# A change to a kernel

A Trainium2 kernel in Tile. Each change is traced through the code before it is run; then its result is given, and at the end why.

## The inputs

From the reference program:

~~~python
D_MODEL = 1024
BATCH = 1
SEQ = 256
DEPTH = 2
GRID_W = 64
CTX_LEN = 256
N_MIXERS = 3
D_FF = 4 * D_MODEL
DEEPNORM_ALPHA = (2 * DEPTH) ** 0.25
DEEPNORM_BETA = (8 * DEPTH) ** -0.25
LN_EPS = 1e-5
RMS_EPS = 1e-6
GLA_HEADS = 4
GLA_DK = D_MODEL // 2
GLA_DV = D_MODEL
GLA_HK = GLA_DK // GLA_HEADS
GLA_HV = GLA_DV // GLA_HEADS
GLA_RANK = 16
GLA_GATE_NORM = 16.0
GLA_CHUNK = 64
GLA_IN = 2 * GLA_DK + 2 * GLA_DV + 2 * GLA_RANK
SSD_DI = 2 * D_MODEL
SSD_HEADDIM = 64
SSD_HEADS = SSD_DI // SSD_HEADDIM
SSD_GROUPS = 8
SSD_REP = SSD_HEADS // SSD_GROUPS
SSD_STATE = 128
SSD_CONV = 5
SSD_CHUNK = 64
SSD_GN = SSD_GROUPS * SSD_STATE
SSD_CONV_DIM = SSD_DI + 2 * SSD_GN
SSD_IN = SSD_DI + SSD_CONV_DIM + 2 * SSD_HEADS
HY_ORDER = 2
HY_SHORT = 3
HY_EMB = 33
HY_FW = 64
HY_DECAY_TARGET = 1e-2
HY_FAST_DECAY = 0.3
HY_SLOW_DECAY = 1.5
HY_FILTER_GAIN = 0.05
HEAD_DIM = 64
ROPE_BASE = 10000.0
EPS = 1e-6
NEG_INF = -1e30
Q_BLOCK = 128
NA_HEADS = 8
NA_WIN_R = 8
NA_WIN_C = 16
def setup_inputs(seed=0):
    out = dict(first_inputs(seed))
    for name, value in second_inputs(seed + 1).items():
        if name != "x":
            out[name + "_2"] = value
    return out
def setup_inputs(seed=0):
    import zlib
    import numpy as np
    out = dict(_drawn_inputs(seed))
    spreads = {}
    factors = {'gla_b_a2': 5.122,
     'gla_norm': 8.0,
     'ssd_conv_b': 8.0,
     'ssd_d': 8.0,
     'ssd_norm': 8.0,
     'na_rpb_2': 8.0,
     'na_q_g_2': 8.0,
     'na_k_g_2': 8.0,
     'mla_cq_g_2': 8.0,
     'mla_ckv_g_2': 6.794,
     'mla_q_g_2': 8.0,
     'mla_k_g_2': 8.0,
     'diff_q_g_2': 8.0,
     'diff_k_g_2': 8.0,
     'diff_lk1_2': 5.045,
     'diff_lq2_2': 8.0,
     'diff_lk2_2': 3.063,
     'diff_subln_g_2': 3.768}
    for name, (base, spread) in spreads.items():
        noise = np.random.default_rng([zlib.crc32(name.encode()), seed]).standard_normal(out[name].shape)
        drawn = base * np.exp(spread * noise) if base else spread * noise
        out[name] = __import__('jax').numpy.asarray(drawn.astype(out[name].dtype))
    for name, factor in factors.items():
        out[name] = (out[name] * factor).astype(out[name].dtype)
    return out
~~~

## The kernel

This version passes the check below. Parts that the changes do not touch are left out, as marked.

~~~python
import math
from collections import deque
from contextlib import ExitStack, contextmanager
import numpy as np
import concourse.bass as bass
import concourse.tile as tile
from concourse import mybir
from concourse.masks import make_identity
F32 = mybir.dt.float32
F32R = mybir.dt.float32r
I32 = mybir.dt.int32
U8 = mybir.dt.uint8
# ... lines 13 to 15 left out
PSUM = bass.MemoryType.PSUM
P = 128
# ... lines 18 to 36 left out
GPK = (1,)
# ... lines 38 to 68 left out
D = 1024
# ... lines 70 to 74 left out
def _tile_w(w, chunks, ku=None):
    kdim = w.shape[0]
    kb = kdim // P
    ku0 = ku
    out, c0 = [], 0
    for wd in chunks:
        ku = ku0 or _ku(kb, wd)
        blk = w[:, c0:c0 + wd].reshape(kb // ku, ku, P, wd).transpose(0, 2, 1, 3)
        out.append(np.ascontiguousarray(blk).reshape(-1))
        c0 += wd
    assert c0 == w.shape[1], (c0, w.shape)
# ... lines 86 to 94 left out
def _gla_masks():
# ... lines 96 to 98 left out
    for c in GLA_LEVELS:
        B = (p // (2 * c)) * 2 * c + c
        f.append(np.where(p >= B, (t >= B) & (t <= p), (t > p) & (t <= B - 1)))
        b.append(np.where(p < B, (t >= p) & (t <= B - 1), (t >= B) & (t < p)))
    f.append(t <= p)
    b.append(t >= p)
# ... lines 105 to 109 left out
    for li, c in enumerate(GLA_LEVELS[2:]):
        same = (j // (2 * c)) == (i // (2 * c))
        jh = (j // c) % 2
        ih = (i // c) % 2
        lv[:, 0, li] = same & (jh == 0) & (ih == 1)
        lv[:, 1, li] = same & (jh == 1) & (ih == 0)
# ... lines 116 to 119 left out
OFF2 = {n: (1024 * sum(w for _, w in IN2[:i]), IN2[i][1]) for i, (n, _) in enumerate(IN2)}
# ... lines 121 to 129 left out
def host_block2(A, I):
# ... lines 131 to 141 left out
    for l in range(2):
# ... lines 143 to 145 left out
        A[f"win2{l}"] = _tile_w(I["w_in_2"][l], [w for _, w in IN2])
# ... lines 147 to 189 left out
    ap[:, 0:16] = a[:, 0:16]
    ap[:, 32:48] = a[:, 16:32]
    A["gwa"] = np.ascontiguousarray(ap.reshape(8, P, 64).transpose(1, 0, 2)).reshape(-1)
    a2 = np.zeros((64, 512), np.float32)
    for d in range(2):
        a2[32 * d:32 * d + 16] = I["gla_w_a2"][0, d]
        a2[32 * d + 16] = I["gla_b_a2"][0, d]
    A["gwa2"] = a2
    A["gnorm"] = np.ascontiguousarray(I["gla_norm"])
    A["gwout"] = _tile_w(I["gla_w_out"][0], [512] * 2)
    w = I["ssd_w_in"][0]
    z, xbc, dt = np.split(w, [2048, 6144], axis=1)
    perm = []
    for g in range(8):
        perm += [np.arange(g * 256, (g + 1) * 256), 2048 + np.arange(g * 128, (g + 1) * 128),
                 3072 + np.arange(g * 128, (g + 1) * 128)]
    perm = np.concatenate(perm)
    cols = [dt]
    for g in range(8):
        cols += [xbc[:, perm[g * 512:(g + 1) * 512]], z[:, g * 256:(g + 1) * 256]]
    A["swin"] = _tile_w(np.concatenate(cols, 1), [64] + [512, 256] * 8)
    cw = np.concatenate([I["ssd_conv_w"][0], I["ssd_conv_b"]], 0)[:, perm]
    A["scw"] = np.ascontiguousarray(cw.reshape(6, 32, P).transpose(2, 1, 0))
    A["sdtb"] = np.ascontiguousarray(I["ssd_dt_bias"].reshape(1, 64))
    A["salog"] = np.ascontiguousarray(I["ssd_a_log"].reshape(1, 64))
    A["sd"] = np.ascontiguousarray(I["ssd_d"])
    A["snorm"] = _col(I["ssd_norm"][0])
    A["swout"] = _tile_w(I["ssd_w_out"][0], [512] * 2)
    m, s, lv, bd = _gla_masks()
    A["gm_f"], A["gm_b"] = m[0], m[1]
    t = np.arange(P)
    A["tri"] = np.concatenate([s[0], s[1], t[:, None] <= t[None], t[:, None] >= t[None]], 1).astype(np.float32)
    A["gmlv"] = lv
    host_block2(A, I)
    A["gmbd"] = bd
    return A
class X:
    def __init__(self, mode):
        self.mode = mode
        self.h, self.l = [], []
class K:
    def __init__(self, tc, A, out, ctx, dbg=None):
        self.tc, self.nc, self.A, self.out, self.ctx = tc, tc.nc, A, out, ctx
        self.dbg = dbg or {}
# ... lines 234 to 239 stand in the diff
        self.n = 0
        nc = self.nc
        self.cst = ctx.enter_context(tc.tile_pool(name="cst", bufs=1))
        self.per = ctx.enter_context(tc.tile_pool(name="per", bufs=1))
        self.sb = None
        self.dr = ctx.enter_context(tc.tile_pool(name="dr", bufs=1, space=bass.MemoryType.DRAM))
        self.hs = [self.dr.tile([P, D], F32, name=f"hs{t}") for t in range(2)]
        self.psp = ctx.enter_context(tc.tile_pool(name="psp", bufs=1, space=PSUM))
        self.ident = self.cst.tile([P, P], F32, name="ident")
        make_identity(nc, self.ident)
        self.ones = self.cst.tile([P, P], F32, name="ones")
        nc.vector.memset(self.ones, 1.0)
        self.mhalf = self.cst.tile([P, 4], F32, name="mhalf")
        nc.vector.memset(self.mhalf, -0.5)
        self.sel = self.cst.tile([P, 8], F32, name="sel")
        nc.vector.memset(self.sel, 0.0)
        for g in range(4):
            nc.vector.tensor_copy(out=self.sel[32 * g:32 * g + 32, :], in_=self.ident[32 * g:32 * g + 32, 32 * g:32 * g + 8])
    @contextmanager
    def phase(self, name):
        old = self.sb
        with self.tc.tile_pool(name=name, bufs=1, reuse_waits="tile") as pool:
            self.sb = pool
            yield
        self.sb = old
    @contextmanager
    def prio(self, d):
        self.tc.cur_priority += d
        yield
        self.tc.cur_priority -= d
    def t(self, shape, tag, bufs=2, dt=F32):
        self.n += 1
        return self.sb.tile(list(shape), dt, name=f"{tag}_{self.n}", tag=tag, bufs=bufs)
    def tp(self, shape, tag, bufs=2, dt=F32):
        self.n += 1
        return self.per.tile(list(shape), dt, name=f"{tag}_{self.n}", tag=tag, bufs=bufs)
    def tx(self, shape, tag, dt):
        self.n += 1
        return self.xp.tile(list(shape), dt, name=f"{tag}_{self.n}", tag=tag, bufs=self.xbufs)
    def ta(self, shape, tag, bufs=2):
        self.n += 1
# ... lines 281 to 287 stand in the diff
    def rsqrt(self, v, n, tag="rsq"):
        nc = self.nc
        y = self.tp([P, 32], tag + "y", 2)[:, :n]
        if n <= POWN:
            nc.gpsimd.tensor_tensor(out=y, in0=v, in1=self.mhalf[:, :n], op=ALU.pow)
            return y
        w = self.tp([P, 32], tag + "w", 2)[:, :n]
        nc.vector.tensor_scalar(out=y.bitcast(I32), in0=v.bitcast(I32), scalar1=1, scalar2=None,
                                op0=ALU.logical_shift_right)
        nc.vector.tensor_scalar(out=y.bitcast(I32), in0=y.bitcast(I32), scalar1=-1, scalar2=0x5F3759DF,
                                op0=ALU.mult, op1=ALU.add)
        nc.vector.tensor_scalar(out=v, in0=v, scalar1=-0.5, scalar2=None, op0=ALU.mult)
        for _ in range(3):
            nc.vector.tensor_tensor(out=w, in0=y, in1=y, op=ALU.mult)
            nc.vector.tensor_tensor(out=w, in0=w, in1=v, op=ALU.mult)
            nc.vector.scalar_tensor_tensor(out=y, in0=w, scalar=1.5, in1=y, op0=ALU.add, op1=ALU.mult)
        return y
    def rows(self, ap1, n, tag, bufs=1):
        r = self.t([P, n], tag, bufs)
        self.nc.sync.dma_start(out=r, in_=ap1.partition_broadcast(P))
        return r
    def unit(self, w, off, ku, wd, mode):
        with self.prio(-self.wprio):
            return self._unit(w, off, ku, wd, mode)
    def _unit(self, w, off, ku, wd, mode):
        nc = self.nc
        n = ku * wd
        raw = self.tp([P, 1024], "wr", 3)
        nc.sync.dma_start(out=raw[:, :n], in_=w[off:off + P * n].rearrange("(p f) -> p f", p=P))
        if mode == "f4":
            return [(raw[:, i * wd:(i + 1) * wd],) for i in range(ku)]
        hi = self.tp([P, 1024], "wh", 2, F32R)
        lo = self.tp([P, 1024], "wl", 2, F32R)
        nc.scalar.copy(out=hi[:, :n], in_=raw[:, :n])
        eng = self.loeng
        if eng == "mix":
            self.nlo = getattr(self, "nlo", 0) + 1
            eng = LOMIX[self.nlo % len(LOMIX)]
        getattr(nc, eng).tensor_tensor(out=lo[:, :n], in0=raw[:, :n], in1=hi[:, :n].bitcast(F32), op=ALU.subtract)
        return [(hi[:, i * wd:(i + 1) * wd], lo[:, i * wd:(i + 1) * wd]) for i in range(ku)]
    def gemm(self, w, off, kb, wd, x, jobs):
        nc = self.nc
        banks, place = [], []
        ku = _ku(kb, wd)
        free = 0
        for kind, c0, nco, t0, nt, sink in jobs:
            nf = nt if kind == "F" else nco
            if free < nf:
                banks.append(dict(ps=self.ps("acc", 4), first=True, left=0))
                free = 512
            b = banks[-1]
            place.append((b, 512 - free, nf))
# ... lines 340 to 342 left out
        for g in range(ng):
# ... lines 344 to 346 left out
            for j0 in range(0, nj, step):
                for low in range(2):
                    for (kind, c0, nco, t0, nt, sink), (b, fo, nf) in zip(jobs[j0:j0 + step], place[j0:j0 + step]):
                        M = nco if kind == "F" else nt
                        o = b["ps"][:M, fo:fo + nf]
                        for i in range(ku):
                            k = g * ku + i
                            wv = parts[i][low][:, c0:c0 + nco]
                            for xp in (x.h[k],) if low else (x.h[k], x.l[k]):
# ... lines 356 to 359 left out
                                mm = nc.tensor.matmul(out=o, lhsT=wv if kind == "F" else xv, rhs=xv if kind == "F" else wv,
                                                      start=b["first"], stop=bool(fin and b["left"] == 0))
                                b["first"] = False
            self.anchor = mm.ins.name
            if self.rate:
                self.tick()
        for (kind, c0, nco, t0, nt, sink), (b, fo, nf) in zip(jobs, place):
# ... lines 367 to 369 left out
    def grow_x(self, x, nk, n):
        for _ in range(nk):
            x.h.append(self.tx([P, n], "xh", F32R if x.mode == "r3" else F32))
            if x.mode == "r3":
                x.l.append(self.tx([P, n], "xl", F32R))
# ... lines 375 to 377 left out
    def put_x(self, x, k, ps, affine=None, t0=0):
        nc = self.nc
        n = x.h[k].shape[1]
        if affine is None:
            h = x.h[k][:, t0:t0 + ps.shape[1]]
            nc.scalar.copy(out=h, in_=ps)
            if x.mode == "r3":
                nc.vector.tensor_tensor(out=x.l[k][:, t0:t0 + ps.shape[1]], in0=ps, in1=h.bitcast(F32), op=ALU.subtract)
            return
        if x.mode == "r3" and all(bi == 0.0 for *_, bi in affine):
            for c0, c1, sc, _ in affine:
                h = x.h[k][:, c0:c1]
                nc.scalar.mul(out=h, in_=ps[:, c0:c1], mul=sc)
                nc.vector.scalar_tensor_tensor(out=x.l[k][:, c0:c1], in0=ps[:, c0:c1], scalar=sc, in1=h.bitcast(F32),
# ... lines 392 to 394 left out
        for c0, c1, sc, bi in affine:
            nc.scalar.activation(out=f[:, c0:c1], in_=ps[:, c0:c1], func=AF.Identity, scale=sc, bias=bi)
# ... lines 397 to 399 left out
    def transposed(self, x, src, affine_of=None, k0=0):
        nc = self.nc
        nt = len(src)
        for i in range(src[0].shape[1] // P):
# ... lines 404 to 406 left out
            self.put_x(x, k0 + i, p[:, :nt * P], None if affine_of is None else affine_of(k0 + i))
# ... lines 408 to 414 left out
        nc.scalar.activation(out=th, in_=x, func=AF.Tanh, scale=0.5)
        nc.vector.scalar_tensor_tensor(out=th, in0=th, scalar=1.0, in1=x, op0=ALU.add, op1=ALU.mult)
        nc.vector.tensor_scalar(out=s[:, :, 6:8], in0=th, scalar1=0.5, scalar2=None, op0=ALU.mult)
        return s
    def ada_chunk(self, w, ch, s, bt, dst, plus, early, group):
        nc = self.nc
        off = ch * 1024 * 512
        b = bt[:, ch * 4:ch * 4 + 4]
        tag = ("ps", 3) if early else self.bgtag
        first, n = group["p"] is None, group["n"]
        i = len(group["dst"])
        group["dst"].append((dst, b, plus))
        for half in range(2):
            x = self.t([P, 2048], "wst", 7) if early else self.ta([P, 2048], "wrd", 1)
            for j in range(2):
                o = off + (2 * half + j) * P * 1024
                src = w[o:o + P * 1024].rearrange("(p f) -> p f", p=P)
                d = nc.sync.dma_start(out=x[:, j * 1024:(j + 1) * 1024], in_=src)
                if not early:
                    self.not_before(d)
            if group["p"] is None:
                group["p"] = self.ps(*tag)
            p = group["p"]
            mms = []
            for g in range(4):
                mms.append(nc.tensor.matmul(
                    out=p[32 * g:32 * g + 32, :], lhsT=s[:, half * 4 + g, 6 - 2 * i:38 - 2 * i],
                    rhs=x[:, g * 512:(g + 1) * 512], start=first and half == 0, stop=i == n - 1 and half == 1))
            self.tc.add_manual_dep(mms[0].ins, d.ins.name, mybir.DependencyInfo(
                mybir.DependencyClass.Sync, mybir.DependencyReason.DATA), reason="starts with the others")
        if i < n - 1:
            yield PEY
            return
        r = self.ta([P, 512], "adac", 2)
        nc.scalar.copy(out=r, in_=p)
        p = self.ps(*tag)
        for j in range(4):
            nc.tensor.matmul(out=p[:, 2 * n * j:2 * n * j + 2 * n], lhsT=r[:, j * P:(j + 1) * P], rhs=self.sel[:, :2 * n],
                             start=j == 0, stop=j == 3)
        for i, (dst, b, plus) in enumerate(group["dst"]):
            for si, d in dst:
                nc.vector.scalar_tensor_tensor(out=d, in0=p[:, 0:8 * n].rearrange("p (j s) -> p s j", j=4)[:, 2 * i + si, :],
                                               scalar=plus, in1=b, op0=ALU.add, op1=ALU.add)
        yield PEY
    def not_before(self, x):
# ... lines 460 to 472 stand in the diff
            dst = [(si, res[si][:, half * 4:half * 4 + 4]) for si in sets]
            self.bg.append(self.ada_chunk(w, 2 * m + half, s, bt, dst, plus, early, group or self.group(1)))
        return res
    def group(self, n):
        return dict(n=n, p=None, dst=[])
    def tick(self):
        self.owed = min(self.owed + self.rate, 8)
        while self.owed > 0 and self.bg:
            self.owed -= self.step()
    def step(self):
        n = next(self.bg[0], 0)
        if n == 0:
            self.bg.popleft()
        return n
    def finish(self, n):
        while len(self.bg) > n:
            self.step()
    def row_of(self, col, tag="row", bufs=4):
        return self.row_load(self.col_to_dram(col), tag, bufs)
    def row_load(self, d, tag="row", bufs=4, eng="sync"):
        r = self.t([P, D], tag, bufs)
        getattr(self.nc, eng).dma_start(out=r, in_=d.rearrange("k p -> (k p)").partition_broadcast(P))
        return r
    def col_to_dram(self, col, bank=("ps", 3)):
        nc = self.nc
        self.n += 1
        d = self.dr.tile([KD, P], F32, name=f"rowd{self.n}")
        p = self.ps(*bank)
        nc.tensor.transpose(p[:KD, :P], col, self.ident)
        t = self.tp([KD, P], "rowt", NRW)
        nc.scalar.copy(out=t, in_=p[:KD, :P])
        nc.sync.dma_start(out=d, in_=t)
        return d
    def row_halves(self, col):
        nc = self.nc
        d = self.col_to_dram(col)
        res = []
        for c in range(2):
            res.append(self.t([P, 512], "btg", NBTG))
            nc.sync.dma_start(out=res[c], in_=d[4 * c:4 * c + 4, :].rearrange("k p -> (k p)").partition_broadcast(P))
        return res
    def stats(self, r, t, half):
        if t not in self.st:
            self.st[t] = self.tp([P, 2, 6], "lnst", 4)
        self.nc.vector.bn_stats(out=self.st[t][:, half, :], in_=r[t][:, half * 512:(half + 1) * 512])
    def norm(self, r, ts, out=None):
# ... lines 519 to 521 left out
        for i, t in enumerate(ts):
# ... lines 523 to 528 left out
        for i, t in enumerate(ts):
            o = r[t] if out is None else out[i]
# ... lines 531 to 541 left out
    def fill_x(self, x, r, c0, cols):
        nc = self.nc
        sc, bi = cols
        for k in range(KD):
# ... lines 546 to 548 left out
            h = x.h[k][:, c0:c0 + 256]
# ... lines 550 to 555 left out
            if x.mode == "r3":
                nc.scalar.copy(out=h, in_=f)
                nc.vector.tensor_tensor(out=x.l[k][:, c0:c0 + 256], in0=f, in1=h.bitcast(F32), op=ALU.subtract)
    def gain(self, r, i, eng=None, after=False):
        eng = eng or getattr(self.nc, GAINENG)
        g, b = self.rows(self.A["lng"][i, :], D, "row", 4), self.rows(self.A["lnb"][i, :], D, "row", 4)
        for x in r:
            o = eng.tensor_tensor(out=x, in0=x, in1=g, op=ALU.mult)
            if after:
                self.not_before(o)
            eng.tensor_tensor(out=x, in0=x, in1=b, op=ALU.add)
    def mod_cols(self, sh, sc1, i):
        nc = self.nc
        if i is None:
# ... lines 570 to 577 left out
    def ffn(self, l, h, u, gates, mode, between=None, later=None):
# ... lines 579 to 581 left out
        acc = [self.t([P, D], "facc", nt) for _ in range(nt)]
# ... lines 583 to 585 left out
        for q in range(4):
# ... lines 587 to 589 left out
            for c in range(2):
                def sink(p, k, c0, hx=hx):
                    n = p.shape[1]
                    cs = slice(c0, c0 + n)
# ... lines 594 to 606 left out
                for c0, m0 in parts:
                    jobs = [("F", m * P, P, c0, m0, (lambda p, k=c * 4 + m: sink(p, k, c0))) for m in range(4)]
                    with self.lo_on(LOENG if len(parts) == 2 and c0 == 0 else "vector"):
                        o = self.gemm(A[f"w1{l}"], off1, KD, 512, u, jobs)
                off1 = o
                if later is not None and q == c == 0:
                    later()
            for c in range(2):
                if nt == 4 and 2 * q + c >= FSTOP:
                    self.rate = 0
                def sink2(p, t):
# ... lines 618 to 621 left out
                    elif q < 3:
# ... lines 623 to 633 left out
                if q == 3 and c == 1 and between is not None:
# ... lines 635 to 641 left out
    def gla(self, u, mode):
        nc, A = self.nc, self.A
        msk = []
        for d, nm in enumerate(("gm_f", "gm_b")):
# ... lines 646 to 649 left out
            msk.append(mr)
# ... lines 651 to 672 left out
        def project(h):
            nonlocal off
            self.rate = GRATE[h]
            qT = self.t([P, 512], "gq", 2)
            kT = self.t([P, 512], "gk", 2)
# ... lines 678 to 685 left out
            jobs = [("F", 0, P, 0, 512, lambda p: nc.scalar.mul(out=qT, in_=p, mul=128 ** -0.5)),
                    ("F", P, P, 0, 512, lambda p: nc.scalar.copy(out=kT, in_=p))]
# ... lines 688 to 691 left out
            return qT, kT, v, sg
        def decay(h):
            hs = slice(h * P, (h + 1) * P)
            hi, lo = [], []
            for d in range(2):
                if h % 2:
                    hi.append(self.tx([P, 512], "xh", F32R))
                    lo.append(self.tx([P, 512], "xl", F32R))
                else:
                    hi.append(self.t([P, 512], "glah", 2, F32R))
                    lo.append(self.t([P, 512], "glal", 2, F32R))
# ... lines 703 to 708 left out
            e = [self.tp([P, 512], "xtmp", 2) for _ in range(2)]
# ... lines 710 to 720 left out
        def states(la, kT, v):
            kdt = self.t([P, 6, P], "gkd", 1)
            kd = {}
            pd = [self.ps(), self.ps()]
            for n, (d, t) in enumerate(((0, 0), (0, 1), (0, 2), (1, 1), (1, 0), (1, 3))):
                for i, x in enumerate(la[d][t]):
                    nc.tensor.matmul(out=pd[d][:, n % 3 * P:n % 3 * P + P], lhsT=strict[:, d * P:(d + 1) * P], rhs=x,
                                     start=i == 0, stop=i == 1)
                kd[d, t] = kdt[:, n, :]
            for d in range(2):
                nc.scalar.activation(out=kdt[:, 3 * d:3 * d + 3, :], in_=pd[d][:, :384].rearrange("p (n c) -> p n c", c=P),
                                     func=AF.Exp, scale=1.0 / 16)
            pk = self.ps()
            for t in range(4):
                nc.tensor.transpose(pk[:, t * P:(t + 1) * P], kT[:, t * P:(t + 1) * P], self.ident)
            pe = self.ps()
            nst = ((0, 1), (0, 2), (1, 0), (1, 3))
            for n, (d, t) in enumerate(nst):
                for i, x in enumerate(la[d][t]):
                    nc.tensor.matmul(out=pe[:, 2 * n:2 * n + 2], lhsT=x, rhs=onesr, start=n == 0 and i == 0,
                                     stop=n == 3 and i == 1)
            et = self.t([P, 8], "get", 2)
            nc.scalar.activation(out=et, in_=pe[:, :8], func=AF.Exp, scale=1.0 / 16)
            S = [[None] * 4, [None] * 4]
            for d, order in ((0, (0, 1, 2)), (1, (1, 0, 3))):
                nxt = {0: 1, 1: 2, 2: 3} if d == 0 else {1: 0, 0: 3, 3: 2}
                prev = None
                for t in order:
                    kx = self.t([P, P], "gkx", 3)
                    nc.vector.tensor_tensor(out=kx, in0=pk[:, t * P:(t + 1) * P], in1=kd[d, t], op=ALU.mult)
                    pkv = self.ps()
                    nc.tensor.matmul(out=pkv[:, :256], lhsT=kx, rhs=v[:, t, :], start=True, stop=True)
                    s = self.t([P, 256], "gS", 6)
                    if prev is None:
                        nc.scalar.copy(out=s, in_=pkv[:, :256])
                    else:
                        n = nst.index((d, t))
                        nc.vector.scalar_tensor_tensor(out=s, in0=prev, scalar=et[:, 2 * n:2 * n + 1], in1=pkv[:, :256],
                                                       op0=ALU.mult, op1=ALU.add)
                    prev = s
                    S[d][nxt[t]] = s
            return S
        def factors(t, d, la, S, qT, kT, after=None):
            tt = slice(t * P, (t + 1) * P)
# ... lines 765 to 777 stand in the diff
            QE = E[:, 256:1024].rearrange("p (l c) -> p l c", c=P)
            made = [(nc.gpsimd if d in GPK else nc.vector).tensor_tensor(out=KE, in0=QE[:, 0:5], in1=ks[:, None, :].to_broadcast([P, 5, P]), op=ALU.mult)]
            made.append(nc.vector.tensor_tensor(out=QE, in0=QE, in1=qs[:, None, :].to_broadcast([P, 6, P]), op=ALU.mult))
            for li, c in ((0, 64), (1, 32)):
                xv = E[:, li * P:(li + 1) * P].rearrange("p (n h c) -> p n h c", h=2, c=c)
                for hf in range(2):
                    src = qs if hf == 1 - d else ks
                    made.append((nc.gpsimd if d in GPX else nc.vector).tensor_tensor(
                        out=xv[:, :, hf, :], in0=xv[:, :, hf, :],
                        in1=src.rearrange("p (n h c) -> p n h c", h=2, c=c)[:, :, hf, :], op=ALU.mult))
# ... lines 788 to 812 stand in the diff
            nc.scalar.copy(out=AT, in_=pa[:, 0:P])
            lv = self.t([P, 320], "glv", 2)
            nc.vector.tensor_tensor(out=lv, in0=pa[:, P:448], in1=lvm, op=ALU.mult)
            R = self.t([P, 32], "gR", 2)
            nc.vector.tensor_reduce(out=R, in_=lv.rearrange("p (l c) -> p c l", c=32), axis=AX.X, op=ALU.add)
            made = nc.vector.copy_predicated(AT.rearrange("p (a b) -> p a b", a=4), bd.rearrange("p (a b) -> p a b", a=4),
# ... lines 819 to 828 stand in the diff
            return mm
        def close(h, osb, ss, sg, t0=0, t1=4):
            s = ss[:, t0:t1]
            nc.vector.tensor_scalar(out=s, in0=s, scalar1=1.0 / 256, scalar2=1e-6, op0=ALU.mult, op1=ALU.add)
            rs = self.rsqrt(s, t1 - t0)
            for t in range(t0, t1):
                nc.vector.scalar_tensor_tensor(out=osb[:, t, :], in0=osb[:, t, :], scalar=rs[:, t - t0:t - t0 + 1],
                                               in1=sg[:, t, :], op0=ALU.mult, op1=ALU.mult)
            if t0 == 0:
                self.grow_x(og, 2, 512)
            for i in range(2):
                p = self.ps()
                for t in range(t0, t1):
                    nc.tensor.transpose(p[:, (t - t0) * P:(t - t0 + 1) * P], osb[:, t, i * P:(i + 1) * P], self.ident)
                self.put_x(og, 2 * h + i, p[:, :(t1 - t0) * P], None, t0 * P)
        la = decay(0)
        qT, kT, v, sg = project(0)
        S = states(la, kT, v)
        f = [factors(0, d, la, S, qT, kT) for d in range(2)]
        for h in range(4):
            ss = self.t([P, 4], "gss", 2)
            osb = self.t([P, 4, 256], "go", 1)
            for t in range(4):
                if t == GST and h < 3:
                    with self.prio(-GSP):
                        S2 = states(la2, nxt[1], nxt[2])
                now, f = f, []
                nxt_f = (t + 1, la, S, qT, kT) if t < 3 else (0, la2, S2, *nxt[:2]) if h < 3 else None
                with self.prio(-GPRIO):
                    pa, mm = products(t, now, qT, kT)
                    if nxt_f:
                        f.append(factors(nxt_f[0], 0, *nxt_f[1:], mm))
                    mm = attend(t, now, pa, S, v, osb, ss)
                    if nxt_f:
                        f.append(factors(nxt_f[0], 1, *nxt_f[1:], mm))
                if h == 3 and GCL and t == 1:
                    close(h, osb, ss, sg, 0, 2)
                if t == 0 and h < 3:
                    la2 = decay(h + 1)
                if t == 1 and h < 3:
                    nxt = project(h + 1)
            with self.prio(CLP if h == 3 else 0):
                close(h, osb, ss, sg, 2 if h == 3 and GCL else 0)
            if h < 3:
                la, S, (qT, kT, v, sg) = la2, S2, nxt
        return og
    def ssd_dt(self, u):
# ... lines 876 to 879 left out
        xb, r = (self.t([P, 4, P], "sM", 3)[:, :, :64] for _ in range(2))
# ... lines 881 to 883 left out
        w = [self.t([P, 4, P], "srt", NRT, F32R).rearrange("p r c -> p (r c)") for _ in range(2)]
# ... lines 885 to 887 left out
        for c0 in (0, 256):
            p = self.ps("acc", 4)
            for k in range(KD):
                for i, (a, b) in enumerate(((0, u.h), (0, u.l), (1, u.h))):
                    nc.tensor.matmul(out=p[:64, :256], lhsT=w[a][:, k * 64:(k + 1) * 64], rhs=b[k][:, c0:c0 + 256],
                                     start=k == i == 0, stop=k + 1 == KD and i == 2)
            nc.scalar.copy(out=sb[:64, c0:c0 + 256], in_=p[:64, :256])
# ... lines 895 to 899 left out
        e, q = (self.t([P, 4, P], "sL", 2)[:, :, :64] for _ in range(2))
# ... lines 901 to 922 left out
        for n, (terms, d) in enumerate(zip(plan, dirs)):
            for i, (m, t) in enumerate(terms):
# ... lines 925 to 929 left out
        for n, t in enumerate((0, 1, 2, 0, 1, 3)):
# ... lines 931 to 933 left out
    def ssd(self, u, mode):
# ... lines 935 to 950 left out
        def bc(a, n=64):
            return a[:, :, None].to_broadcast([P, a.shape[1], n])
# ... lines 953 to 958 left out
        for g in range(8):
            hs = slice(g * 4, g * 4 + 4)
            xc = []
            def conv(p, j, s0, g=g, xc=xc):
                ns = p.shape[1] // 256
# ... lines 964 to 967 left out
                for tap in (0, 1, 3, 4):
                    o0, o1 = max(0, 2 - tap), 256 - max(0, tap - 2)
                    i0, i1 = o0 + tap - 2, o1 + tap - 2
                    nc.vector.scalar_tensor_tensor(out=c[:, :, o0:o1], in0=pv[:, :, i0:i1], scalar=w[:, tap:tap + 1],
# ... lines 972 to 974 left out
                if j == len(xc):
                    xc.append(self.t([P, 2, 256], "sxc", 8))
# ... lines 977 to 1004 left out
            for t in range(4):
# ... lines 1006 to 1010 left out
                btok.append(b)
                px = p[:, 0:256].rearrange("p (r c) -> p r c", c=64)
                for n, tt in enumerate((0, 1, 2, 0, 1, 3)):
                    if tt == t:
# ... lines 1015 to 1017 left out
                if t >= 2:
# ... lines 1019 to 1022 left out
                    xd.append((x, w))
            S = [[None, None], [None, None]]
# ... lines 1025 to 1043 left out
            for t in range(2):
# ... lines 1045 to 1051 left out
                for d in range(2):
                    for i, x in enumerate((dah.bitcast(F32), dal)):
# ... lines 1054 to 1109 left out
    def out_resid(self, w, kb, x, h, gates, fac=None, between=None):
        nc = self.nc
        nt = len(h)
        res = [self.t([P, D], "yacc", nt) for _ in range(nt)]
        off = 0
        self.wprio = OWP[nt == 2]
        todo = []
        pool = fac is None and ORP
# ... lines 1118 to 1120 left out
        for c in range(2):
            cs = slice(c * 512, (c + 1) * 512)
            def sink(p, t, c=c, cs=cs):
                if fac is None:
# ... lines 1125 to 1137 left out
                hc = h[t][c] if isinstance(h[t], list) else h[t][:, cs]
# ... lines 1139 to 1142 left out
            if ORS and between is not None:
                todo.append((off, jobs))
                off += kb * P * 512
                continue
            if c == 1 and between is not None:
# ... lines 1148 to 1151 left out
        if todo:
            for o, jobs in todo:
                self.gemm(w, o, kb, 512, x, jobs[:2])
            between(res)
            for o, jobs in todo:
# ... lines 1157 to 1159 left out
    def block1(self, mode="r3", upto=99):
# ... lines 1161 to 1172 left out
        def load_x(tag, eng="sync"):
            xt = []
            for t in range(4):
# ... lines 1176 to 1178 left out
                xt.append(x)
# ... lines 1180 to 1199 left out
        with self.phase("gla"):
# ... lines 1201 to 1205 left out
            self.rate, self.bgtag = 0, ("aps", 1)
        with self.phase("ffn0"):
# ... lines 1208 to 1229 left out
            r = self.ffn(0, r, u, gates0, mode, between0, lambda r=r: self.gain(r, 0, after=True))
# ... lines 1231 to 1240 left out
        with self.phase("ffn1"):
# ... lines 1242 to 1244 left out
            for c in range(2):
                cs = slice(c * 512, (c + 1) * 512)
                g, b = (self.ta([P, 512], "adac", 2) for _ in range(2))
                nc.sync.dma_start(out=g, in_=A["lng"][1, cs].partition_broadcast(P))
                nc.sync.dma_start(out=b, in_=A["lnb"][1, cs].partition_broadcast(P))
                for t in range(2):
# ... lines 1251 to 1254 left out
                    h[t].append(x)
# ... lines 1256 to 1262 left out
            with self.tc.tile_pool(name="xpf", bufs=1, reuse_waits="tile") as self.xp:
# ... lines 1264 to 1273 left out
            y = [self.ty() for _ in range(4)]
# ... lines 1275 to 1283 left out
    def ctx_norm(self):
        nc = self.nc
        self.yt = [self.dr.tile([P, 256], F32, name=f"yt{k}") for k in range(KD)]
        y = [self.t([P, D], "yctx", 2) for _ in range(2)]
# ... lines 1288 to 1322 left out
    def open_xp2(self):
        self.xbufs = XB2
        e = self.ctx.enter_context
        self.xp = e(self.tc.tile_pool(name="xp2", bufs=1, reuse_waits="tile", side="right"))
        self.yp = e(self.tc.tile_pool(name="yp", bufs=1, reuse_waits="tile", side="right"))
    def ty(self):
        self.n += 1
        return self.yp.tile([P, D], F32, name=f"by_{self.n}", tag="by", bufs=4)
    def b_mod(self, l):
        am = self.am2[l]
        res = []
        for si in range(2):
            c = self.tp([P, KD], "bsc", 4)
            self.nc.vector.tensor_tensor(out=c, in0=am[1][si], in1=self.ng2[l], op=ALU.mult)
            res.append((c, am[0][si]))
        return res
    def b_norm_to_x(self, u, y, c0, cols):
        self.b_norm(y)
        self.fill_x(u, y, c0, cols)
    def b_norm(self, y):
        nc = self.nc
        xa = self.tp([P, 2, 2], "bxa", 2)
        for t in range(2):
            for half in range(2):
                sq = self.tp([P, 512], "xtmp", 2)
                nc.scalar.activation(out=sq, in_=y[t][:, half * 512:(half + 1) * 512], func=AF.Square,
                                     accum_out=xa[:, half, t:t + 1])
# ... lines 1350 to 1360 left out
    def gt(self, src, width, n, sink, bank=("acc", 4)):
        nc = self.nc
        for j in range(n):
            p = self.ps(*bank)
            for t, x in enumerate(src):
# ... lines 1366 to 1378 left out
    def lo_on(self, eng, keep=False):
        old = self.loeng, self.rate
# ... lines 1381 to 1384 left out
        self.loeng, self.rate = old
# ... lines 1386 to 1389 left out
    def take_heads(self, p, raw, ss, i, g, dim):
        nc = self.nc
        if raw is not None:
# ... lines 1393 to 1401 left out
    def rope(self, v, tab, half):
        nc = self.nc
        g = v.shape[1]
        c = tab[:, None, 0:half].to_broadcast([P, g, half])
        s = tab[:, None, half:2 * half].to_broadcast([P, g, half])
        a, b = v[:, :, 0:half], v[:, :, half:2 * half]
        w = self.t([P, 128], "brw", 1) if g * half == 64 else self.t([P, 512], "brx", NBRX)
        w = [w[:, i * g * half:(i + 1) * g * half].rearrange("p (g d) -> p g d", d=half) for i in range(2)]
# ... lines 1410 to 1415 left out
    def groups(self, toks):
        toks = list(toks)
        g = [[i for i, t in enumerate(toks) if t < 2]] if toks[0] < 2 else []
        return g + [[i] for i, t in enumerate(toks) if t >= 2]
    def split(self, p, sc):
        nc = self.nc
        r, n = p.shape
# ... lines 1423 to 1429 left out
    def scores(self, q, k, rows, g):
        nk = 512 // len(g)
        p = self.ps()
        for n, i in enumerate(g):
            for m, (a, b) in enumerate(((0, 0), (0, 1), (1, 0))):
# ... lines 1435 to 1458 left out
    def pv(self, e, g, vs, o):
        n = len(g)
        pt = self.e_transposed(e, n)
        for i, t in enumerate(g):
# ... lines 1463 to 1465 left out
    def b_qk(self, l, name, toks, u, raw, gain, rope=None, split=False, ctx=None):
        nc = self.nc
        toks = list(toks)
# ... lines 1469 to 1472 left out
        if ctx is not None:
# ... lines 1474 to 1479 left out
        def fin():
            rs = self.head_rs(ss, 8 * len(toks), 64)
            for i, t in enumerate(toks):
                w = self.scale_heads(raw[i], rs, i, 8, 64)
                if rope is not None:
# ... lines 1485 to 1489 left out
            def sink(j, p):
                res.append(self.split(p, gain[1] if rope is not None else self.gc[:, gain:gain + 1]))
# ... lines 1492 to 1494 left out
    def b_v(self, l, name, u, split=False):
        v = [self.t([P, 512], "bv", 8) for _ in range(4)]
        rest = self.b_in(l, name, range(4), u, lambda p, t: self.nc.scalar.copy(out=v[t], in_=p), split)
        return (rest, v) if split else v
    def units(self, n, toks):
        gs = self.groups(toks)
        return [(j, g, g is gs[0], g is gs[-1]) for j in range(n) for g in gs]
    def ahead(self, units, first, second):
        todo = None
        for x in units:
            r = first(*x)
            if todo is not None:
                second(*todo[0], todo[1])
            todo = (x, r)
        second(*todo[0], todo[1])
    def b_soft_core(self, n, toks, head, v, res, c0, bias=None):
        nc = self.nc
        sums, acc = {}, {}
        def first(j, g, new, end):
# ... lines 1514 to 1517 left out
            if bias is not None and toks[g[0]] >= 2:
# ... lines 1519 to 1531 left out
        def second(j, g, new, end, es):
            if new:
                acc[j] = self.ps("aps", 1)
            po = acc[j]
            n = len(g)
            pts = [self.e_transposed(e, n) for e in es]
            for i in range(4 // n):
                for h in range(2):
                    hs = slice((2 * (c0 + j) + h) * 64, (2 * (c0 + j) + h + 1) * 64)
                    nc.tensor.matmul(out=po[64 * h:64 * h + 64, g[0] * P:(g[0] + n) * P], lhsT=v[i][:, hs],
                                     rhs=pts[h][:, i * n * P:(i + 1) * n * P], start=i == 0, stop=i == 4 // n - 1)
            if end:
                self.tcopy(res[c0 + j][:, :len(toks) * P], po[:, :len(toks) * P])
        self.ahead(self.units(n, toks), first, second)
    def b_na_core(self, l, ops, toks):
        qT, kT, v = ops
        res = [self.t([P, 512], "bo", 8) for _ in range(4)]
        hp = [slice(64 * h, 64 * h + 64) for h in range(2)]
        self.b_soft_core(4, toks, lambda j, h: (qT[j], kT[j], hp[h]), v, res, 0,
# ... lines 1551 to 1558 left out
    def b_lora(self, l, name, toks, u, raw, nk, g0, mode, kr=None):
        nc = self.nc
        toks = list(toks)
        dim = nk * P
        ss = self.t([P, 32], "bss", 4)
        def sink(p, t):
# ... lines 1565 to 1568 left out
            if kr is not None:
# ... lines 1570 to 1582 left out
    def mla_fin(self, name, raw, ss, toks, gain, scale):
        nc = self.nc
        rs = self.head_rs(ss, 4 * len(toks), 96)
        for i, t in enumerate(toks):
# ... lines 1587 to 1590 left out
        res = []
        def sink(j, p):
            res.append(self.split(p, scale))
        self.gt(raw[:len(toks)], 96, 4, sink, GTB[name])
        return res
    def b_mla_q(self, l, half, x, raw, toks):
        toks = list(toks)
# ... lines 1598 to 1600 left out
        self.gemm(self.A[f"wuq{l}"], half * 384 * 384, 3, 384, x, jobs)
        return lambda: self.mla_fin(f"q{half}", raw, ss, toks, 0, 96 ** -0.5)
    def b_mla_kv(self, l, half, x, raw, kr, v):
        nc = self.nc
        ss = self.t([P, 32], "bss", 4)
        def sink(p, t):
# ... lines 1607 to 1610 left out
            nc.scalar.copy(out=v[t][:, half * 256:half * 256 + 256].rearrange("p (h d) -> p h d", d=64),
# ... lines 1612 to 1617 left out
        self.gemm(self.A[f"wukv{l}"], half * 256 * 512, 2, 512, x, jobs)
        return lambda: self.mla_fin(f"k{half}", raw, ss, list(range(4)), 96, 1.0)
    def b_mla_core(self, half, ops, toks, res):
        qT, kT, v = ops
        self.b_soft_core(2, toks, lambda j, h: (qT[2 * j + h], kT[2 * j + h], slice(0, 96)), v, res, 2 * half)
    def b_diff_core(self, l, ops, toks):
        nc = self.nc
        qT, kT, v = ops
        nt = len(toks)
        res = [self.t([P, 512], "bo", 8) for _ in toks]
        ss = self.t([P, 32], "bsd", 1)
        acc = {}
        def first(h, g, new, end):
# ... lines 1631 to 1634 left out
            for m in range(2):
                hp = slice(64 * m, 64 * m + 64)
                pair.append(self.scores(qT[h], kT[h], hp, g))
# ... lines 1638 to 1647 left out
        def second(h, g, new, end, e):
            if new:
                acc[h] = self.ps("aps", 1)
            po = acc[h]
            self.pv(e, g, [x[:, h * P:(h + 1) * P] for x in v], lambda i: po[:, i * P:(i + 1) * P])
            if not end:
                return
            for i in range(nt):
                o = res[i][:, h * P:(h + 1) * P]
                nc.scalar.copy(out=o, in_=po[:, i * P:(i + 1) * P])
# ... lines 1658 to 1665 left out
    def b_zt(self, l, b, u, toks):
# ... lines 1667 to 1669 left out
        res = [self.t([P, 512], "btg", NBTG)[:, :n] for _ in range(4)]
# ... lines 1671 to 1687 left out
    def b_gate(self, o, sz):
        for a, b in zip(o, sz):
            a = a[:, :b.shape[1]]
# ... lines 1691 to 1708 left out
    def b_merge(self, l, b, c, u, toks, x, y, tg=None):
        nc = self.nc
        tg = tg or self.b_gm(l, b, c, u, toks)
        def sink(p, i):
            ys = y[i][:, c * 512:(c + 1) * 512]
            g = tg[i]
            if b == 0:
                nc.vector.scalar_tensor_tensor(out=ys, in0=g, scalar=1.0, in1=p, op0=ALU.add, op1=ALU.mult)
            else:
                nc.vector.scalar_tensor_tensor(out=g, in0=g, scalar=1.0, in1=p, op0=ALU.add, op1=ALU.mult)
                nc.vector.tensor_tensor(out=ys, in0=ys, in1=g, op=ALU.add)
# ... lines 1720 to 1743 left out
    def block2(self, mode="r3", upto=99):
# ... lines 1745 to 1748 left out
        if not hasattr(self, "first2"):
            self.open_xp2()
            y, u = [self.ty() for _ in range(4)], self.new_x(mode, KD, 512)
# ... lines 1752 to 1757 left out
        with self.phase("b2"):
# ... lines 1759 to 1764 left out
            for l in range(2):
# ... lines 1766 to 1799 left out
                mv = [self.t([P, 512], "bv", 8) for _ in range(4)]
                o1 = [self.t([P, 512], "bo", 8) for _ in range(4)]
# ... lines 1802 to 1813 left out
                raw = [self.t([P, 512], "braw", 4) for _ in range(4)] if BRAW else yb
# ... lines 1815 to 1844 left out
                def part(ts):
                    for c in range(2):
                        cs = slice(c * 512, (c + 1) * 512)
                        def sink(p, t):
# ... lines 1849 to 1854 left out
                            if l == 0:
                                getattr(nc, Q3).dma_start(out=self.x2[1][t][:, cs], in_=r)
                                self.dump(f"x2_{t}_{c}", r)
# ... lines 1858 to 1861 left out
                if l == 0:
                    ynew = [self.ty() for _ in range(4)]
# ... lines 1864 to 1870 left out
    def setup2(self):
        A, nc = self.A, self.nc
        xd = [[A["ctx2"][t * P:(t + 1) * P, :] for t in range(2)], []]
        for l in range(2):
            for t in range(2 if l == 0 else 4):
                xd[l].append(self.dr.tile([P, D], F32, name=f"x2_{l}_{t}"))
        self.x2 = xd
        self.ng2, self.bt2 = [], []
        for l in range(2):
            g = self.cst.tile([P, KD], F32, name=f"ng2{l}")
            nc.scalar.dma_start(out=g, in_=A[f"ng2{l}"])
            self.ng2.append(g)
            b = self.cst.tile([P, 24], F32, name=f"adabc2{l}")
            nc.scalar.dma_start(out=b, in_=A[f"adabc2{l}"])
            self.bt2.append(b)
# ... lines 1886 to 1894 left out
    def xacc(self, half, t):
        if half == 0 and t == 0:
            self.xa = self.t([P, 2, 4], "bxa", 2)
        return self.xa[:, half, t:t + 1]
    def gt2(self, x, src, half):
        n = len(src) * P
        self.gt([r[:, half * 512:(half + 1) * 512] for r in src], P, 4,
                lambda j, p: self.put_x(x, 4 * half + j, p, [(0, n, 0.5, 0.0)]), ("ps", 3))
def build(tc, A, out, dbg=None, **kw):
    with ExitStack() as ctx:
        k = K(tc, A, out, ctx, dbg)
        k.xbufs = 16
        upto = kw.get("upto", 99)
        with tc.tile_pool(name="adap", bufs=1) as k.adap:
            k.xstack = ExitStack()
            k.xp = k.xstack.enter_context(tc.tile_pool(name="xp1", bufs=1, side="right"))
# ... lines 1911 to 1921 left out
def kernel(**inputs):
# ... lines 1923 to 1926 left out
    A = {k[3:]: nc.dram_tensor(k, v.shape, mybir.dt.from_np(v.dtype), kind="ExternalInput").ap()
# ... lines 1928 to 1933 left out
~~~

## The check

Each version is built for the chip and then run in the instruction-level simulator with its race detector on. The run must end, and the outputs must be finite and agree with the reference within bounds. A version can fail by a data race, a semaphore race, a deadlock, NaN or inf, wrong values, a read of memory that it has not written, or a refusal by the build. The simulator fills memory that was never written with NaN and refuses most reads of bytes that still belong to an earlier tile. Tile gives a tile its slot at its first write; tiles of one tag take their slots in the order in which the code first writes them, while other ready work may be reordered; a deadlock over slots is found when the kernel is built. The race detector takes semaphore waits and drains, with what follows from them, as order. Queue order serves between TensorE's matmuls and transposes, except in the row-tile case below; on another engine it does not order a compute instruction's write after an earlier compute instruction's read, whatever the distance. It also counts as data races, when nothing orders them, two engines on one PSUM bank and 32-partition quadrant, reads included; two matmuls from different row tiles of one tiling mode into one bank and quadrant; and two Pool instructions in which different Q7 cores both read or both write the same 16 partitions, the cores being counted from each operand's start partition. A wait on an engine's compute instruction covers its earlier compute instructions. Most reads of SBUF or PSUM bytes last written under another tensor's name are refused, padding included.

## Change 1, to the kernel above

~~~diff
--- before.py
+++ after.py
@@ -234,6 +234,7 @@
         self.bg = deque()
         self.rate, self.owed, self.anchor = 0, 0, None
         self.st = {}
+        self.banks, self.before = {}, {}
         self.loeng = "vector"
         self.bgtag = ("aps", 1)
         self.wprio = WPRIO
@@ -281,7 +282,11 @@
         return self.adap.tile(list(shape), F32, name=f"{tag}_{self.n}", tag=tag, bufs=bufs)
     def ps(self, tag="ps", bufs=3, shape=(P, 512)):
         self.n += 1
-        return self.psp.tile(list(shape), F32, name=f"{tag}_{self.n}", tag=tag, bufs=bufs)
+        p = self.psp.tile(list(shape), F32, name=f"{tag}_{self.n}", tag=tag, bufs=bufs)
+        ring = self.banks.setdefault(tag, [])
+        ring.append((p, p[:].tensor.name))
+        self.before[id(p)] = ring[-1 - bufs][1] if len(ring) > bufs else None
+        return p
     def dump(self, name, ap):
         if name in self.dbg:
             self.nc.sync.dma_start(out=self.dbg[name], in_=ap)
@@ -460,13 +465,27 @@
         if self.anchor is not None:
             self.tc.add_manual_dep(x.ins, self.anchor, mybir.DependencyInfo(
                 mybir.DependencyClass.NoSync, mybir.DependencyReason.SCHED_ONLY), reason="not ahead of its unit")
-    def wait_for(self, x, *ys):
-        for y in ys:
-            self.tc.add_manual_dep(x.ins, y.ins.name, mybir.DependencyInfo(
+    def names(self, args, name):
+        return any(hasattr(a, "bass_ap") and a.bass_ap.tensor.name == name for a in args)
+    def last_users(self, p):
+        old, res = self.before.get(id(p)), {}
+        if old is None:
+            return []
+        for i in reversed(self.nc.cur_bb.bb.instructions):
+            if i.engine == mybir.EngineType.PE:
+                if self.names(i.outs, old):
+                    break
+            elif i.engine not in res and self.names(i.ins, old):
+                res[i.engine] = i
+        return list(res.values())
+    def run(self, mms, tiles=(), made=(), after=None):
+        for y in [m.ins for m in made] + [i for p in tiles for i in self.last_users(p)]:
+            self.tc.add_manual_dep(mms[0].ins, y.name, mybir.DependencyInfo(
                 mybir.DependencyClass.Sync, mybir.DependencyReason.DATA), reason="starts with the others")
-    def follows(self, x, y):
-        self.tc.add_manual_dep(x.ins, y.ins.name, mybir.DependencyInfo(
-            mybir.DependencyClass.NoSync, mybir.DependencyReason.SCHED_ONLY), reason="order of a run")
+        for a, b in zip([after] + mms if after is not None else mms, mms if after is not None else mms[1:]):
+            self.tc.add_manual_dep(b.ins, a.ins.name, mybir.DependencyInfo(
+                mybir.DependencyClass.NoSync, mybir.DependencyReason.SCHED_ONLY), reason="order of a run")
+        return mms[-1]
     def ada(self, w, m, s, bt, sets, tag, plus=0.0, early=False, group=None):
         res = {si: self.cst.tile([P, KD], F32, name=f"{tag}_{m}_{si}") for si in sets}
         for half in range(2):
@@ -765,13 +784,8 @@
             qs, ks = qT[:, tt], kT[:, tt]
             E = self.t([P, 1024], "gE", 3)
             ps = [self.ps() for _ in range(2)]
-            for half in (1, 0):
-                for i, x in enumerate(la[d][t]):
-                    mm = nc.tensor.matmul(out=ps[half], lhsT=x, rhs=msk[d][:, half * 512:(half + 1) * 512],
-                                          start=i == 0, stop=i == 1)
-                    if after is not None:
-                        self.follows(mm, after)
-                    after = mm
+            self.run([nc.tensor.matmul(out=p, lhsT=x, rhs=msk[d][:, half * 512:(half + 1) * 512], start=i == 0, stop=i == 1)
+                      for half, p in enumerate(ps) for i, x in enumerate(la[d][t])], ps, (), after)
             for half, p in enumerate(ps):
                 nc.scalar.activation(out=E[:, half * 512:(half + 1) * 512], in_=p, func=AF.Exp, scale=1.0 / 16)
             KE = self.t([P, 5, P], "gKE", 3)
@@ -788,25 +802,24 @@
             return E, KE, QE, (made[0], made[-1])
         def products(t, f, qT, kT):
             tt = slice(t * P, (t + 1) * P)
-            pa = self.ps("aps", 1)
+            pa, mms = self.ps("aps", 1), []
             for i in range(2):
-                mm = nc.tensor.matmul(out=pa[:, 0:P], lhsT=kT[:, tt], rhs=qT[:, tt], start=i == 0, stop=i == 1)
-                if i == 0:
-                    self.wait_for(mm, *f[0][3], *f[1][3])
+                mms.append(nc.tensor.matmul(out=pa[:, 0:P], lhsT=kT[:, tt], rhs=qT[:, tt], start=i == 0, stop=i == 1))
             for d, (E, KE, QE, _) in enumerate(f):
                 for li in range(5):
                     for b in range(4):
                         bs = slice(b * 32, b * 32 + 32)
                         c0 = P + (d * 5 + li) * 32
-                        nc.tensor.matmul(out=pa[bs, c0:c0 + 32], lhsT=KE[:, li, bs], rhs=QE[:, li, bs],
-                                         start=True, stop=True)
+                        mms.append(nc.tensor.matmul(out=pa[bs, c0:c0 + 32], lhsT=KE[:, li, bs], rhs=QE[:, li, bs],
+                                                    start=True, stop=True))
                 for li, c in ((0, 64), (1, 32)):
                     for n in range(P // (2 * c)):
                         b0 = n * 2 * c
                         j0, i0 = (b0, b0 + c) if d == 0 else (b0 + c, b0)
-                        mm = nc.tensor.matmul(out=pa[j0:j0 + c, i0:i0 + c], lhsT=E[:, li * P + j0:li * P + j0 + c],
-                                         rhs=E[:, li * P + i0:li * P + i0 + c], start=True, stop=True)
-            return pa, mm
+                        mms.append(nc.tensor.matmul(
+                            out=pa[j0:j0 + c, i0:i0 + c], lhsT=E[:, li * P + j0:li * P + j0 + c],
+                            rhs=E[:, li * P + i0:li * P + i0 + c], start=True, stop=True))
+            return pa, self.run(mms, [pa], f[0][3] + f[1][3])
         def attend(t, f, pa, S, v, osb, ss):
             qdec = [f[d][2][:, 5, :] for d in range(2)]
             AT = self.t([P, P], "gAT", 2)
@@ -819,10 +832,8 @@
                                              R[:, None, :].to_broadcast([P, 4, 32]))
             po = self.ps()
             todo = [(qdec[d], S[d][t]) for d in range(2) if S[d][t] is not None] + [(AT, v[:, t, :])]
-            for i, (a, b) in enumerate(todo):
-                mm = nc.tensor.matmul(out=po[:, :256], lhsT=a, rhs=b, start=i == 0, stop=i == len(todo) - 1)
-                if i == 0:
-                    self.wait_for(mm, made)
+            mm = self.run([nc.tensor.matmul(out=po[:, :256], lhsT=a, rhs=b, start=i == 0, stop=i == len(todo) - 1)
+                           for i, (a, b) in enumerate(todo)], [po], [made])
             nc.scalar.copy(out=osb[:, t, :], in_=po[:, :256])
             sq = self.t([P, 256], "gsq", 1)
             nc.scalar.activation(out=sq, in_=osb[:, t, :], func=AF.Square, accum_out=ss[:, t:t + 1])
~~~

### Trace

1. The diff, in order.
 - `__init__`: two new dicts, `self.banks` and `self.before`.
 - `ps()`: the tile is kept in a ring per tag. `self.before[id(p)]` holds the name of the tile `bufs` places earlier. Shapes, tags and bufs stay.
 - `wait_for` and `follows` go; `names`, `last_users` and `run` come.
 - `factors`: the four mask matmuls go through `run`, and half 0 now precedes half 1.
 - `products`: all matmuls into the one `aps` bank are collected and chained.
 - `attend`: the two or three matmuls into `po` (tag `ps`) are collected and chained.
 No shape, semaphore increment or explicit wait is written; no on-chip bytes are added.

2. `self.banks, self.before = {}, {}` stands after `self.st = {}`, in the group before `self.n = 0` and before `self.psp` is made. Can `ps()` run before the dicts exist? `self.psp.tile` needs `self.psp`, which is assigned later in `__init__`, so no. `self.n` is also incremented first, as before.

3. The ring by hand, tag `ps`, bufs 3. Calls 1 to 3: ring length 1 to 3, `len(ring) > bufs` false, `before` None. Call 4: length 4, `ring[-4]` is tile 1. Call 5 gives tile 2. For `aps`, bufs 1: call 1 gives None, call 2 gives `ring[-2]`, tile 1. For `acc`, bufs 4, call 5 gives `ring[-5]`, tile 1. The index never leaves the list. Could `id(p)` be reused by a later object and return an old name? The ring holds `p` itself, so no id is freed.

4. Is the tile named by `before` really the former holder of the slot? Not always. In `states`, `pk` lives through three `pkv` tiles per direction while these share the remaining slots, so distance 3 in the ring need not be the same slot. What rests on that guess? Only `last_users`, which adds edges. The slot itself is still given at the first write, and the first writer's wait for the release of the real former tile is generated by Tile. A wrong guess costs an extra wait or saves none; it removes no order.

5. `last_users`, walked. It scans `nc.cur_bb.bb.instructions` backwards. For each non-PE engine it keeps the latest instruction whose `ins` name the old tile, and it stops at a PE instruction whose `outs` name it. For the `po` of `attend`, suppose the old tile is a `factors` bank: its reader is `nc.scalar.activation(out=E[...], in_=p...)`, so one ACT instruction is returned. For `products`, the old `pa` is read by ACT (`nc.scalar.copy(out=AT...)`) and DVE (`lv`), so two are returned. If the list or the attribute yielded no match, the result would be an empty list, and the version would fall back to Tile's own edges. How the builder's instruction records are laid out is not shown; `hasattr(a, "bass_ap")` guards the operands.

6. Can these edges form a cycle? The edge goes from `mms[0]` to an instruction found in the list when `run` is called. `run` receives the matmuls already traced, so could a user of the old tile stand after `mms[0]`? Between `mms[0]` and the last of `mms` only matmuls of the same run are traced: the comprehension in `factors`, the loops in `products` and the comprehension in `attend` contain nothing else. The users are non-PE, so every one precedes `mms[0]`. All Sync edges point backwards in program order.

7. One `factors` call is waiting on two banks at once: `ps` holds two tiles, so `mms[0]` waits for the users of the tiles three back from each. With ring positions n and n+1 these are n-3 and n-2. Does anything reading n-2 need tile n? Readers of n-2 already in the list depend on earlier instructions only, and tile n has no earlier instruction. So the early wait may idle PE but cannot lock. Under `prio(-GPRIO)` other work may be moved, but the first writes of one tag follow code order, and that order satisfies every edge.

8. The NoSync chain. In `factors` with `after` set: `zip([after] + mms, mms)` pairs (after, m0), (m0, m1), (m1, m2), (m2, m3). With `after` None it is `zip(mms, mms[1:])`: three pairs. The removed loop made the same pairs. In the t = 0 call, `f = [factors(0, d, la, S, qT, kT) ...]`, `after` is None. For t = 1 of d = 0, `after` is the value returned by `products`; for d = 1 it is that of `attend`. `run` returns `mms[-1]`, a matmul result with `.ins`, so both are usable. All are backward edges on PE.

9. Half order. The passing lines ran `for half in (1, 0)`, now 0 then 1 by `enumerate(ps)`. Mask columns still go with their bank: `half*512:(half+1)*512` for `ps[half]`. The exponentials use the same enumeration, so E columns 0:512 come from half 0. Each bank starts with `i == 0` and ends with `i == 1`. Numerically nothing moves.

10. `products`: per direction 20 matmuls of 32 columns plus 1 + 2 = 3 level matmuls; with the two base ones, 2 + 46 = 48. Does chaining alter the accumulation? The base pair adds into columns 0:128; then each `start=True` matmul clears bits over the bank and its quadrants. The PSUM page of the Trainium skill says that only bits are cleared, not data. Nothing adds after the base pair, and the level matmuls overwrite inside 0:128 as before. Both operands of every matmul span all 128 partitions, so no row tiles differ; only column tiles do. The chain keeps the trace order on PE, a queue whose matmuls the TensorE page gives as completing in program order.

11. Operands of `run`: `f[0][3] + f[1][3]` joins two tuples `(made[0], made[-1])`, four results, each with `.ins`. `[made]` in `attend` is the `copy_predicated` result, used previously with `.ins` too. `tiles` defaults are iterables. Does dropping `wait_for` lose a wait? The same Sync edges on the first matmul are rebuilt in `run`, with the same class and reason.

12. PSUM conflicts: could a matmul now enter a bank while ACT or DVE still reads it? The slot release remains, and the added waits name such readers. The ACT copy of `po` and the next writer of that slot are ordered by the release. No new cross-engine access is made.

13. Left-over callers: `wait_for` and `follows` had callers in the three gla functions; all are replaced. Whether a hidden line calls either, or whether a hidden method is named `run` or `names`, cannot be read here.

14. Weighing. The riskiest new element is the two-bank wait on `mms[0]` in `factors`, closed by step 6: every user found precedes it. The remaining risk is builder behaviour around `cur_bb` and hidden names. The forecast is that the version ends with right values, its order only stricter than before.

Verdict before the run: it passes the check (chance of passing: 85 in 100).

### Result

The version deadlocked.

~~~text
DeadlockException: Deadlock detected!
Tile gS_269_1404 (needed by I-1405, InstTensorScalarPtr from kernel.py::777) is waiting for a slot of tag 'gS' of pool 'gla' (bufs=6); all of that tag's slots are held by gS_140_732, gS_146_744, gS_257_1380, gS_260_1386, gS_263_1392, gS_266_1398.
Tile gv_337_1774 (needed by I-1988, InstTensorCopy from kernel.py::700) is waiting for a slot of tag 'gv' of pool 'gla' (bufs=2); all of that tag's slots are held by gv_200_1014, gv_96_473.
Tile acc_476_2536 (needed by I-2544, InstMatmult from kernel.py::365) is waiting for a slot of tag 'acc' of pool 'psp' (bufs=4); all of that tag's slots are held by acc_352_1864, acc_353_1865, acc_354_1866, acc_355_1867.
Tile wh_494_2630 (needed by I-2632, InstTensorCopy from kernel.py::326) is waiting for a slot of tag 'wh' of pool 'per' (bufs=2); all of that tag's slots are held by wh_479_2540, wh_482_2570.
Tile wr_502_2718 (needed by I-2719, InstDMACopy from kernel.py::321) is waiting for a slot of tag 'wr' of pool 'per' (bufs=3); all of that tag's slots are held by wr_493_2628, wr_496_2658, wr_499_2688.
If the tiles on a line above must be live at the same time, raise bufs= for their tag or give some of them another tag.
  line 1941, in kernel: with tile.TileContext(nc, schedule_with_timeline_sim=True) as tc:
~~~

## Trying a fix

The first line says that `gS_269`, written by a `scalar_tensor_tensor` in `states`, lacks a slot: `gS_140`, `gS_146` and four new tiles (257 to 266) hold all six. The spacing of three makes 269 the fifth state. The old two are likely `S[0][3]` and `S[1][3]`, freed only by `attend(3)`, with `GST` likely 3. After `pkv4, pkv5, pkv6` the ring holds F0, F1, `po`. `run` makes F0's first matmul wait for `pkv5`'s reader, the blocked instruction, and `po`'s for `pkv6`'s. `po`'s first write follows F0 and F1, so `attend` never frees `gS`. The change's `last_users` waits set this off. The other lines follow. A repair must omit waits on `pkv` readers; clearing their ring names covers `factors` and `attend` at once and adds no bytes.

~~~diff
--- before.py
+++ after.py
@@ -769,4 +769,5 @@
                     nc.vector.tensor_tensor(out=kx, in0=pk[:, t * P:(t + 1) * P], in1=kd[d, t], op=ALU.mult)
                     pkv = self.ps()
+                    self.banks["ps"][-1] = (pkv, None)
                     nc.tensor.matmul(out=pkv[:, :256], lhsT=kx, rhs=v[:, t, :], start=True, stop=True)
                     s = self.t([P, 256], "gS", 6)
~~~

With no name in the ring, the runs after `states` get no edge to a state update. `pkv5` and `pkv6` may hold two `ps` banks; the third serves F0, F1 and `po` in turn, as before the change, and `attend` frees `gS`. Tile's own release waits still guard every bank, and the ring keeps `pkv` alive. No bytes are added. The remaining risk is another blocked reader hidden behind this one, in `close` or a left-out line. Chance of passing: 83 in 100.

The patched version passed the check.

The run confirms that no deadlock is left once no run waits for a `pkv` reader; the patched version was not run on a chip. The patch cures the fault for the check. It gives up those starting waits, also harmless ones after the first `states(la, kT, v)`. "A repair must omit waits on `pkv` readers" is too strong: by the code, eight `gS` slots would also break this cycle, space allowing. `GST` 3 and the old states' names were guesses.

## Why change 1 failed

The deciding rule comes from the code and the message: a wait on an earlier instruction is safe only if that instruction, and the work it depends on, can get their slots without work behind the wait. Slots come from whatever is released, so three places back need not be the former holder. Before the change, `pk`'s slot could serve `factors` and `attend` while two `pkv` tiles stayed held, with Tile's own release waits as the only waits for a bank.

On a chip. The build stops while the instructions are being ordered, so no program exists and nothing reaches a chip.

The trace in hindsight. Step 7 went wrong: "Readers of n-2 already in the list depend on earlier instructions only". The reader in question also depends on a `gS` slot, and that slot is released by `attend`, which is later in the code. Its close, "that order satisfies every edge", counted first writes and left out releases.

Step 4 saw the right place, that `pk` breaks the distance rule, but closed on "A wrong guess costs an extra wait or saves none". Step 6 tested only whether edges point backwards in program order, which rules out a cycle only when no slot wait points forwards. Step 14 rested on it, so "its order only stricter than before" was taken as harmless.

The printed `bufs` of 6 for `gS`, six tiles per `states` call, and the call standing before `attend(t, ...)` show it. `GST` is not printed, but an iteration that takes the branch still has its own `S` tiles unread. The patched version leaves the 48 matmuls of step 10 as they are, and that count is correct.

To carry over. When a change adds a wait on an earlier instruction, check which tile slots that instruction and the work it depends on still need, and whether their release comes only from work behind the new wait. Counting `bufs` places back in a tag need not give the slot's former holder when lifetimes differ.
